# A change to a kernel

A Trainium2 kernel in raw Bass. Each change is traced through the code before it is run; then its result is given, and at the end why.

## The inputs

From the reference program:

~~~python
D_MODEL = 1024
BATCH = 1
SEQ = 512
DEPTH = 2
N_MIXERS = 2
HEAD_DIM = 64
A_Q_HEADS = 12
A_KV_HEADS = 4
A_GROUP = A_Q_HEADS // A_KV_HEADS
WINDOW = 128
BLOCK = 128
SPAN = BLOCK + 2 * WINDOW
B_HEADS = 12
GRID_W = 64
NB_ROWS_MAX = 8
NB_COLS = 16
MEM_HEADS = 4
MEM_LEN = 256
N_BUCKETS = 32
MAX_DISTANCE = 128
D_FF = -(-8 * D_MODEL // (3 * 256)) * 256
RMS_EPS = 1e-6
A_IN = (A_Q_HEADS + 2 * A_KV_HEADS + MEM_HEADS) * HEAD_DIM
B_IN = (3 * B_HEADS + MEM_HEADS) * HEAD_DIM
MIX_WIDTH = (A_Q_HEADS + MEM_HEADS) * HEAD_DIM
NEG = -1e30
DEPTH_2 = 1
CHUNK = 64
RWKV_HEAD_DIM = 64
RWKV_WIDTH = D_MODEL
RWKV_HEADS = RWKV_WIDTH // RWKV_HEAD_DIM
CONV_WIDTH = D_MODEL
CONV_KERNEL = 31
DECAY_LORA = D_MODEL // 16
A_LORA = D_MODEL // 16
V_LORA = D_MODEL // 32
G_LORA = D_MODEL // 8
D_FF_2 = -(-8 * D_MODEL // (3 * 256)) * 256
N_IN_COLS = 3 * RWKV_WIDTH + 2 * CONV_WIDTH + 2 * D_MODEL
LN_EPS = 1e-5
GN_EPS = 64e-5
_drawn_inputs = setup_inputs
def setup_inputs(seed=0):
    out = dict(first_inputs(seed))
    for name, value in second_inputs(seed + 1).items():
        if name != "x":
            out[name + "_2"] = value
    return out
def setup_inputs(seed=0):
    import zlib
    import numpy as np
    out = dict(_drawn_inputs(seed))
    spreads = {}
    factors = {'sink_a': 8.0,
     'post_ffn_norm_2': 3.04,
     'decay_w1_2': 3.373,
     'decay_w2_2': 3.676,
     'gn_w_2': 4.063,
     'gn_b_2': 48.262,
     'conv_b_2': 8.0,
     'conv_ln_b_2': 36.916,
     'conv_ln_w_2': 5.798}
    for name, (base, spread) in spreads.items():
        noise = np.random.default_rng([zlib.crc32(name.encode()), seed]).standard_normal(out[name].shape)
        drawn = base * np.exp(spread * noise) if base else spread * noise
        out[name] = __import__('jax').numpy.asarray(drawn.astype(out[name].dtype))
    for name, factor in factors.items():
        out[name] = (out[name] * factor).astype(out[name].dtype)
    return out
~~~

## The kernel

This version passes the check below. Parts that the changes do not touch are left out, as marked.

~~~python
import numpy as np
import concourse.bass as bass
from concourse import mybir
from contextlib import ExitStack
P = 128
D = 1024
KD = D // P
TOK = 512
NT = TOK // P
HD = 64
HEADS = 12
MEM = 256
# ... lines 13 to 15 left out
RH = D // HD
C = 64
NC = TOK // C
# ... lines 19 to 41 left out
    half = np.arange(P) // HD
# ... lines 43 to 45 left out
    half, exact = 16, 8
# ... lines 47 to 82 left out
M_STRICT, M_INCL, M_UP, M_LOW, M_EYE, M_CENTER = 0, 1, 2, 3, 9, 10
class Panel:
    def __init__(self, src, kc, scale=None, split=False, by_side=False):
        self.src, self.kc, self.scale, self.split, self.by_side = src, kc, scale, split, by_side
# ... lines 87 to 90 left out
def build(nc, t, out, scratch):
# ... lines 92 to 95 left out
    with ctx:
# ... lines 97 to 100 left out
        sg = Signals()
        base = 16512
        cursor = [base]
        def at(name, shape, offset, dt=f32):
            return nc.alloc_sbuf_tensor_at(name, shape, dt, offset=offset)
        def take(name, shape, dt=f32):
# ... lines 107 to 110 left out
        ident = take("ident", [P, P])
        head_ones = take("head_ones", [P, P])
        masks = take("masks", [P, 11, C])
# ... lines 114 to 143 left out
        h_off = cursor[0]
# ... lines 145 to 181 left out
        u_r, u_k, u_v, u_w, u_kk, u_b = (at(f"u_{n}", [P, KD, TOK], big + i * unit)
                                         for i, n in enumerate(("r", "k", "v", "w", "kk", "b")))
        x_hi = at("x_hi", [P, KD, TOK], big, f32r)
        x_lo = at("x_lo", [P, KD, TOK], big + unit, f32r)
        m_hi = at("m_hi", [P, KD, TOK], big, f32r)
        m_lo = at("m_lo", [P, KD, TOK], big + 2 * unit, f32r)
        ro = big + 6 * unit
# ... lines 189 to 195 stand in the diff
        state = at("state", [P, KD, HD], x_off + 24576)
        rk_stat = at("rk_stat", [P, 64], big + 98304)
        y_var = at("y_var", [P, 64], big + 98304 + 256)
        y_rstd = at("y_rstd", [P, 64], big + 98304 + 512)
        pick = [at("pick0", [P, 8, HD], big + 98304 + 768, f32r), at("pick1", [P, 8, HD], o_mem + 4096, f32r)]
        rows_hi = at("rows_hi", [P, TOK], x_off + 26624, f32r)
# ... lines 202 to 211 left out
        ps = ctx.enter_context(nc.psum_tensor("ps", [P, 8, 512], f32))
# ... lines 213 to 281 left out
        for which in RKV_ORDER:
# ... lines 283 to 309 left out
        def units(layer):
            lst = []
            for tile in range(8):
                for blk in range(NT):
                    for e in range(2):
                        u = {"tile": tile, "e": e, "blk": blk, "sink": None, "bias": None}
                        rows = slice(HD * e, HD * e + HD)
# ... lines 317 to 322 left out
                        elif layer == 0:
# ... lines 324 to 328 left out
                            c0 = (lo_k - blk + 1) * P
# ... lines 330 to 333 left out
                        else:
# ... lines 335 to 339 left out
                            c0 = s0 - (P * blk - 64)
# ... lines 341 to 352 left out
        def turned_out(eng, layer, i):
            of_act = [k for k in range(NU) if turned_by_act(k)]
            of_dve = [k for k in range(NU) if not turned_by_act(k)]
            if turned_by_act(i):
                eng.wait_ge(sg["pt_by_act"], layer * len(of_act) + of_act.index(i) + 1)
            else:
                eng.wait_ge(sg["pt_by_dve"], layer * len(of_dve) + of_dve.index(i) + 1)
        def turned_parts(u, i):
            rows = [m for _, m, _ in u["v"]]
# ... lines 362 to 380 left out
        def oldest_first(slots_of):
            taken, slots = {}, []
            for p in range(len(panels)):
                for i in slots_of(p):
                    taken.setdefault(i, p - 0.5 if p >= 8 else i - 8)
                slot = min(slots_of(p), key=lambda i: taken[i])
# ... lines 387 to 396 left out
        loaded_at, count = [], [0] * 4
        for p, pan in enumerate(panels):
            count[raw_slot[p]] += 80 if pan.by_side else 32 if pan.split else 16
            loaded_at.append(count[raw_slot[p]])
# ... lines 401 to 465 stand in the diff
        vec_loads = []
        i = 0
        while i < len(VECS):
            name = VECS[i]
            cnt = VECS.count(name)
            if name == "r_k_2":
                rows = t[name][0].rearrange("(c e) n -> c (e n)", e=2)
            else:
                a = t[name] if len(t[name].shape) == 2 else t[name][0]
                rows = a.rearrange("v (c p) -> (v c) p", p=P)
# ... lines 476 to 762 left out
                    nc.gpsimd.tensor_tensor(wk["triT"][:, j % 2, hs, :], wk["lab_eye"][:, hs, :],
                                            masks[:, M_UP:M_UP + 1, :].broadcast_to([P, 8, C]), ALU.mult
                                            ).then_inc(sg["triT_first"], 1)
# ... lines 766 to 791 left out
        def _(act):
# ... lines 793 to 795 left out
            def link(ins):
                own[0] += 1
                ins.then_inc(sg["act_own"], 1)
                act.wait_ge(sg["act_own"], own[0])
# ... lines 800 to 825 left out
            def rows_high(bank, j0, j1):
                act.wait_ge(sg["head_rows_clear"], 2)
                nc.scalar.activation(rows_hi[0:16, j0 * P:j1 * P], ps[0:16, bank, j0 * P:j1 * P], ACT.Copy
                                     ).then_inc(sg["rows_hi"], 1)
# ... lines 830 to 1157 left out
            def decay_of(c):
                act.wait_ge(sg["w_sig"], KD)
                act.wait_ge(sg["rk_kept"], 1)
# ... lines 1161 to 1167 left out
                nc.scalar.activation(decay_end[:, c, :], cum[:, :, C - 1], ACT.Exp, scale=-DECAY).then_inc(sg["decay"], 1)
            def staged(i, b):
                if i >= 2:
                    act.wait_ge(sg[f"z_out{i % 2}"], 16 * (i // 2))
                nc.scalar.activation(z_t[i % 2], ps[:, b, :], ACT.Copy).then_inc(bank_free[b], 1)
            def beside(i):
                if i == 2:
                    mean()
                if i == 5:
                    for c in range(KD):
                        act.wait_ge(sg["conv_centered"], c + 1)
                        nc.scalar.activation(u_w[:, c, :], u_kk[:, c, :], ACT.Square).then_inc(sg["conv_sq"], 1)
# ... lines 1180 to 1192 left out
                if i == max(W_SLOTS):
                    act.wait_ge(sg["rk_sums"], KD)
                    nc.scalar.activation(rk_stat[:, :], ps[:, 7, 0:8 * KD], ACT.Copy).then_inc(sg["rk_kept"], 1)
# ... lines 1196 to 1203 left out
            for i, b in groups("conv_out"):
                staged(2 * KD + i, b)
                beside(2 * KD + i)
            act.wait_ge(sg["x_out"], 16)
            for par in range(2):
# ... lines 1209 to 1239 stand in the diff
            nc.scalar.activation(y_var[:, 48:64], ps[:, Y_SUM_BANK, 0:16], ACT.Sqrt, scale=1.0 / HD, bias=eps[:, 2:3]
                                 ).then_inc(sg["y_std"], 1)
            act.wait_ge(sg["y_rows"], 1)
            rows_high(Y_ROW_BANK, 3, 4)
            for c in range(KD):
                act.wait_ge(sg["t_ready"], n["t"] + c + 1)
                nc.scalar.activation(h_hi[:, c, :], u_r[:, c, :], ACT.Copy).then_inc(hh, 1)
# ... lines 1247 to 1257 left out
            for c, b in groups("rwkv_out"):
                act.wait_ge(sg["t_ready"], n["t"] + c + 1)
                nc.scalar.activation(m_hi[:, c, :], u_kk[:, c, :], ACT.Copy).then_inc(hh, 1)
# ... lines 1261 to 1268 left out
        def _(dve):
            n = {"rms": 0, "spread": 0, "hid": 0, "step": 0, "post": 0, "gate": 0, "pre": 0, "scaled": 0}
            own = [0]
            def link(ins):
                own[0] += 1
                ins.then_inc(sg["dve_own"], 1)
                dve.wait_ge(sg["dve_own"], own[0])
            def rstd(blocks=NT, first=0):
                n["rms"] += 1
                dve.wait_ge(sg["std_ready"], n["rms"])
                nc.vector.reciprocal(tok_stat[:, 1, first:blocks], tok_stat[:, 0, first:blocks]).then_inc(sg["row_ready"], 1)
# ... lines 1280 to 1282 left out
            def sum_squares(sq, count=KD - 1):
                for c in range(count):
                    n["post"] += 1
                    dve.wait_ge(sg["post_sq"], n["post"])
                    if c:
                        dve.wait_ge(sg["sum_step"], n["step"])
                        nc.vector.tensor_tensor(sq[:, 0, :], sq[:, 0, :], sq[:, c, :], ALU.add).then_inc(sg["sum_step"], 1)
# ... lines 1290 to 1337 left out
            def sum_pre(c):
                n["pre"] += 1
                dve.wait_ge(sg["pre_sq"], n["pre"])
                if c:
# ... lines 1342 to 1344 left out
                    ins = nc.vector.tensor_tensor(o, pre_sq[:, c, :], a, ALU.add)
# ... lines 1346 to 1372 left out
            def joint_in_halves(post, version, late_gain):
# ... lines 1374 to 1378 left out
                def scale(c, half):
                    part = cols_of(half)
# ... lines 1381 to 1572 left out
            def bias_beside():
# ... lines 1574 to 1577 left out
                for k in range(5 * (done[0] - 11), min(5 * (done[0] - 10), 3 * HEADS)):
                    h2, ty = k // 3, k % 3
                    ins = nc.vector.tensor_tensor(
# ... lines 1581 to 1649 left out
            for i in range(3 * KD):
# ... lines 1651 to 1654 left out
                nc.vector.scalar_tensor_tensor(u[:, c, 1:TOK], ps[:, g % 4, 0:TOK - 1], vec("mu_rkv_2", c, which),
                                               u[:, c, 1:TOK], ALU.mult, ALU.add).then_inc(bank_free[g % 4], 1)
                conv(6)
            conv(len(conv_steps))
            def add_up(src, ready):
                acc = ps[:, 6, :]
                for c in range(1, KD):
# ... lines 1662 to 1664 left out
                    ins = nc.vector.tensor_tensor(o, src[:, c, :], a, ALU.add)
                    if c < KD - 1:
                        link(ins)
                ins.then_inc(sg["conv_sum"], 1)
# ... lines 1669 to 1720 left out
            nc.vector.memset(state[:, :, :], 0.0).then_inc(sg["state_clear"], 1)
            dve.wait_ge(sg["w_sig"], KD)
            for row in (rows_hi, rows_lo):
                nc.vector.tensor_scalar(row[:, :], u_r[:, 0, :], 0.0, None, ALU.mult).then_inc(sg["head_rows_clear"], 1)
# ... lines 1725 to 1776 stand in the diff
                dve.wait_ge(hh, parts_before(10) + c + 1)
                nc.vector.tensor_tensor(h_lo[:, c, :], u_r[:, c, :], h_hi[:, c, :].bitcast(f32), ALU.subtract
                                        ).then_inc(hl, 1)
            def low_of_merged(c):
                dve.wait_ge(hh, parts_before(11) + c + 1)
                nc.vector.tensor_tensor(m_lo[:, c, :], u_kk[:, c, :], m_hi[:, c, :].bitcast(f32), ALU.subtract
                                        ).then_inc(hl, 1)
            dve.wait_ge(sg["y_std"], 2)
            nc.vector.reciprocal(y_rstd[:, 48:64], y_var[:, 48:64]).then_inc(sg["y_rec"], 1)
            dve.wait_ge(sg["rows_hi"], 5)
# ... lines 1787 to 1811 left out
            for c in range(KD):
# ... lines 1813 to 1819 left out
                nc.vector.tensor_tensor(u_kk[:, c, :], u_kk[:, c, :], u_b[:, c, :], ALU.add).then_inc(sg["t_ready"], 1)
# ... lines 1821 to 1827 left out
            for half in range(2):
                spread()
                part = cols_of(half)
                for c in range(KD + 1):
# ... lines 1832 to 1836 left out
                    if c % 2 == 1:
                        dve.wait_ge(sg["post_scaled"], base + KD * half + c)
                        x = x_res[:, c - 1, part]
                        nc.vector.tensor_tensor(x, x, h_out[:, c - 1, part], ALU.add).then_inc(sg["x_new_dve"], 1)
# ... lines 1841 to 1847 left out
        def _(pe):
            n = {"sum": 0, "hid": 0, "post": 0, "t": 0, "copies": 0, "sq": 0, "step": 0, "out": 0, "pre": 0}
            def chunk_sums(src, first, last, blocks=NT):
                for j in range(blocks):
                    ins = nc.tensor.matmul(ps[:, 4, j:j + 1], src[:, j * P:(j + 1) * P], ones_col[:, 0:1],
# ... lines 1853 to 2260 left out
            def beside(i):
# ... lines 2262 to 2281 left out
                for c in W_SLOTS.get(i, ()):
                    pre_w(c)
            project("z", between={i: (lambda i=i: beside(i)) for i in range(2 * KD)})
            project("conv_out", between={i: (lambda i=i: beside(2 * KD + i)) for i in range(KD)})
            pe.wait_ge(*reader[0])
            pe.wait_ge(sg["w_sig"], KD)
# ... lines 2288 to 2295 stand in the diff
                two = pick[c // 4][:, 2 * (c % 4):2 * (c % 4) + 2, :].rearrange("p e n -> p (e n)")
# ... lines 2297 to 2311 stand in the diff
                            dst = ps[:, banks[e], c * C:(c + 1) * C]
                            if kind == "v":
                                work = [(1 - cb, u_v[rows, c, tokens(i, cb)], masks[rows, M_CENTER, :]) for cb in range(2)]
                            elif kind == "bk":
                                work = [(block, src[rows, c, tokens(*i)], masks[rows, M_EYE, :])
                                        for src, block in ((u_b, i[1]), (u_k, 1 - i[1]))]
                            elif kind == "labT":
# ... lines 2319 to 2423 stand in the diff
                    pe.wait_ge(sg["t_ready"], T_GATE + c - 1)
                else:
                    bank_clear(pe, GATE_BANKS[c])
                nc.tensor.matmul(ps[:, GATE_BANKS[c % 2], :], g2[:, c * P:(c + 1) * P], lora_g[:, :], start=True, stop=True
# ... lines 2428 to 2430 left out
            pe.wait_ge(sg["y_sq"], NC)
# ... lines 2432 to 2437 left out
            pe.wait_ge(sg["y_rec"], 2)
# ... lines 2439 to 2447 left out
            for c in range(KD + 3):
                if c < KD:
                    if c >= 2:
                        pe.wait_ge(sg["y_scaled"], c - 1)
                    spread_of_heads(c, Y_SPREAD_BANKS[c % 2]).then_inc(sg["y_spread"], 1)
# ... lines 2453 to 2494 left out
    for name, shape in (("tvec", (HEADS, 16, 512)), ("rpb_rows", (16, 8 * (HEADS * 8 * 31 + 16) + 16)), ("x", (P, KD, TOK)), ("z", (2 * KD, P, TOK)),
                        ("conv", (KD, P, TOK))):
# ... lines 2497 to 2501 left out
~~~

## The check

Each version is built for the chip and then run in the instruction-level simulator with its race detector on. The run must end, and the outputs must be finite and agree with the reference within bounds. A version can fail by a data race, a semaphore race, a deadlock, NaN or inf, wrong values, a read of memory that it has not written, or a refusal by the build. The simulator fills memory that was never written with NaN and refuses most reads of bytes that still belong to an earlier tile.

## Change 1, to the kernel above

~~~diff
--- before.py
+++ after.py
@@ -189,7 +189,7 @@
         wk = {}
         for n, shape, o in (("lab_eye", [P, RH, C], h_off), ("triT", [P, 2, RH, C], h_off + 4096),
                             ("tri", [P, RH, C], h_off + 12288), ("z", [P, RH, C], h_off + 16384),
-                            ("lak", [P, RH, C], h_off + 20480), ("xx", [P, 2, RH, C], h_off + 24576),
+                            ("lak", [P, RH, C], h_off + 20480), ("xx", [P, 2, 2, 8, C], h_off + 24576),
                             ("mrbk", [P, 2, 2, RH, C], x_off), ("bk", [P, 2, RH, C], x_off + 16384),
                             ("uv", [P, 2, 2, RH, C], big + 3 * unit)):
             wk[n] = at("wk_" + n, shape, o)
@@ -401,65 +401,88 @@
         def freed(eng, g):
             eng.wait_ge(bank_free[g % 4], g // 4 + 1)
         LEVELS = 5
-        def inverse(j):
-            first = [[("labT", j), ("lakT", j)], [("v", j)], [("mr", (j, 0))], [("tri_first", j)]]
+        SIDE_OF_Z = (None, None, "second", "both", "second", "both")
+        SIDE_OF_TURN = (None, "second", "first", "first", "first", "first")
+        def bit_of(colour, h):
+            first, second = h >> 1 & 1, h >> 2 & 1
+            return {None: 0, "first": first, "second": second, "both": first ^ second}[colour]
+        def place(colour, h):
+            first, second, e = h >> 1 & 1, h >> 2 & 1, h & 1
+            column = {None: h % 8, "second": 2 * first + e}.get(colour, 2 * second + e)
+            return bit_of(colour, h), slice(column * C, column * C + C)
+        def four_ways(colour, half):
+            heads = range(8 * half, 8 * half + 8)
+            if colour is None:
+                return [(h, cb) for h in heads for cb in range(2)]
+            stay, cross = ([h for h in heads if bit_of(colour, h) == b] for b in range(2))
+            return [(h, cb) for pair in zip(stay, cross) for h in pair for cb in range(2)]
+        def placed(colour, tile, slot):
+            two = ps[:, 2 * slot:2 * slot + 2, 0:4 * C]
+            if colour is None:
+                return [(tile, ps[:, 2 * slot, :].rearrange("p (h n) -> p h n", n=C))]
+            if colour == "second":
+                return [(tile.rearrange("p (b k) n -> p b k n", b=2), two.rearrange("p b (k n) -> p b k n", n=C))]
+            if colour == "first":
+                return [(tile.rearrange("p (q b k) n -> p b q (k n)", b=2, k=2), two.rearrange("p b (q m) -> p b q m", q=2))]
+            pairs = tile.rearrange("p (g k) n -> p g k n", k=2)
+            return [(pairs[:, (slice(0, 4, 3), slice(1, 3))[b]], two[:, b, :].rearrange("p (g k n) -> p g k n", g=2, k=2))
+                    for b in range(2)]
+        def xx_slot(h):
+            return 4 * (h & 1) + 2 * (h >> 3) + (h >> 1 & 1)
+        def halves_of(kind, *key):
+            return [(kind, key + (half,)) for half in range(2)]
+        def turns(j, l):
+            if l == LEVELS:
+                return halves_of("triT", j, l)
+            return [(kind, (j, l, half)) for half in range(2) for kind in ("tri", "triT")]
+        products = []
+        for j in range(NC // 2):
+            products += [("labT", j), ("lakT", j)]
+            if j == 0:
+                products += [("v", j), ("mr", (j, 0)), ("mr", (j, 1))] + halves_of("tri_first", j)
+                beside = {1: [("bk", (0, 0))], 2: [("bk", (0, 1))], 3: [], 4: []}
+                after = {}
+            else:
+                x0, u0, ys0, x1, u1, ys1 = [(k, i) for i in (2 * j - 2, 2 * j - 1) for k in ("x", "u", "ys")]
+                products += [x0, ("v", j), ("mr", (j, 0)), ("mr", (j, 1)), u0] + halves_of("tri_first", j)
+                bk0, bk1 = ([("bk", (j - 1, cb))] if j > 1 else [] for cb in range(2))
+                products += bk0
+                beside = {1: [ys0], 2: [x1], 3: [u1], 4: [ys1]}
+                after = {1: [("rows", 0)] if j == NC // 2 - 1 else [], 2: bk1, 3: [("sums", j - 2)] if j >= 2 else []}
+            beside[LEVELS] = [("lv", j)]
             for l in range(1, LEVELS + 1):
-                first.append([("z", (j, l))])
-                first.append([("tri", (j, l)), ("triT", (j, l))] if l < LEVELS else [("triT", (j, l))])
-            return first
-        def chain(j):
-            return [(k, i) for i in (2 * j, 2 * j + 1) for k in ("x", "u", "ys")]
-        products = []
-        for j in range(NC // 2 + 1):
-            here = inverse(j) if j < NC // 2 else []
-            beside = {}
-            if j < NC // 2:
-                beside = {2: [("mr", (j, 1))], 4: [], 12: [("lv", j)]}
-            if j == NC // 2 - 1:
-                beside[6] = [("rows", 0)]
-            if 2 <= j < NC // 2:
-                beside[8] = [("sums", j - 2)]
-            if j:
-                if j < NC // 2:
-                    after = (0, 3, 5, 7, 9, 11)
-                    for k, p in zip(after, chain(j - 1)):
-                        beside[k] = beside.get(k, []) + [p]
-                    beside[4] = [("bk", (j - 1, 0)), ("bk", (j - 1, 1))]
-                else:
-                    x0, u0, ys0, x1, u1, ys1 = chain(j - 1)
-                    products += [x0, ("bk", (j - 1, 0)), u0, ("bonus", 0), ("sums", 2), ys0, ("bonus", 1), x1,
-                                 ("bonus", 2), ("bonus", 3), u1, ("rstd", 0), ys1]
-            for k, group in enumerate(here):
-                products += group + beside.get(k, [])
+                products += halves_of("z", j, l) + beside[l] + turns(j, l) + after.get(l, [])
+        x0, u0, ys0, x1, u1, ys1 = [(k, i) for i in (NC - 2, NC - 1) for k in ("x", "u", "ys")]
+        products += [x0, ("bk", (NC // 2 - 1, 0)), u0, ("bonus", 0), ("sums", 2), ys0,
+                     ("bonus", 1), x1, ("bonus", 2), ("bonus", 3), u1, ("rstd", 0), ys1]
         product_at = {p: m for m, p in enumerate(products)}
-        assert products[-1] == ("ys", NC - 1)
-        def no_state(kind, i, half):
-            return kind == "ys" and i == NC - 1 and half == 1
+        assert len(product_at) == len(products)
+        def slot_of(m):
+            return (m - len(products)) % 4
+        def parts_of(product):
+            if product[0] in ("tri_first", "z", "tri", "triT", "x") or product == ("ys", NC - 1):
+                return (0,)
+            return (0, 1)
+        done_at, out_at, before_at = {}, {}, []
+        total, outs = 0, [0] * 8
+        for m, product in enumerate(products):
+            before_at.append(tuple(outs[2 * slot_of(m) + part] for part in range(2)))
+            for part in parts_of(product):
+                total += 1
+                outs[2 * slot_of(m) + part] += 1
+                done_at[product, part] = total
+                out_at[product, part] = outs[2 * slot_of(m) + part]
+        bank_out = [sg[f"bank_out{i}"] for i in range(8)]
         def bank_clear(eng, bank):
-            uses = [m for m in range(len(products)) if m % 4 == bank // 2 and not no_state(*products[m], bank % 2)]
-            eng.wait_ge(bank_out[bank], len(uses))
+            eng.wait_ge(bank_out[bank], outs[bank])
         def side(block):
             return slice(64 * block, 64 * block + 64)
-        def parts(kind, half, i, bank):
-            hs = slice(8 * half, 8 * half + 8)
-            src = ps[:, bank, :].rearrange("p (h n) -> p h n", n=C)
-            if kind == "u":
-                return [(wk["uv"][side(i % 2), i // 2 % 2, i % 2, hs, :], src[side(i % 2)])]
-            if kind == "tri":
-                return [(wk["tri"][:, hs, :], src)]
-            if kind == "triT":
-                return [(wk["triT"][:, i[0] % 2, hs, :], src)]
-            if kind == "lv":
-                return [(wk["xx"][:, i % 2, hs, :], src)]
-            if kind == "bk":
-                return [(wk["bk"][:, i[1], half::2, :], src)]
-            return [(wk["uv"][side(1 - cb), i % 2, cb, half::2, :], src[side(1 - cb)]) for cb in range(2)]
-        bank_out = [sg[f"bank_out{i}"] for i in range(8)]
-        def half_out(eng, kind, i, half):
-            if no_state(kind, i, half):
-                return
+        def written(eng, product, part=0):
+            eng.wait_ge(sg["product_done"], done_at[product, part])
+        def half_out(eng, kind, i, part=0):
             m = product_at[(kind, i)]
-            eng.wait_ge(bank_out[2 * (m % 4) + half], m // 4 + 1)
+            if part in parts_of((kind, i)):
+                eng.wait_ge(bank_out[2 * slot_of(m) + part], out_at[(kind, i), part])
         def product_out(eng, kind, i):
             half_out(eng, kind, i, 0)
             half_out(eng, kind, i, 1)
@@ -1209,31 +1232,55 @@
                 act.wait_ge(sg[f"z_out{par}"], 16 * 3 * KD // 2)
             nc.scalar.activation(eps[:, 7:8], eps[:, 0:1], ACT.Sqrt)
             for m, (kind, i) in enumerate(products):
-                for half in range(2):
-                    bank = 2 * (m % 4) + half
-                    if kind == "ys" and half == 0:
-                        act.wait_ge(sg["product_done"], 2 * m + 1)
-                        y = ps[:, bank, :].rearrange("p (c n) -> p c n", n=C)
-                        nc.scalar.activation(u_k[:, :, i * C:(i + 1) * C], y, ACT.Square).then_inc(sg["y_sq"], 1)
-                        nc.scalar.activation(u_r[:, :, i * C:(i + 1) * C], y, ACT.Copy).then_inc(bank_out[bank], 1)
+                slot = slot_of(m)
+                for part in parts_of((kind, i)):
+                    bank = 2 * slot + part
+                    product = (kind, i)
+                    src = ps[:, bank, :].rearrange("p (h n) -> p h n", n=C)
+                    if kind == "ys" and part == 0:
+                        written(act, product)
+                        nc.scalar.activation(u_k[:, :, i * C:(i + 1) * C], src, ACT.Square).then_inc(sg["y_sq"], 1)
+                        nc.scalar.activation(u_r[:, :, i * C:(i + 1) * C], src, ACT.Copy).then_inc(bank_out[bank], 1)
                     if kind == "rows":
-                        act.wait_ge(sg["product_done"], 2 * m + half + 1)
-                        rows_high(bank, 2 * half, 2 * half + 2)
+                        written(act, product, part)
+                        rows_high(bank, 2 * part, 2 * part + 2)
                     if kind == "sums":
-                        act.wait_ge(sg["product_done"], 2 * m + half + 1)
-                        k = 16 * i + 8 * half
+                        written(act, product, part)
+                        k = 16 * i + 8 * part
                         nc.scalar.activation(y_var[:, k:k + 8], ps[:, bank, 0:8], ACT.Copy).then_inc(bank_out[bank], 1)
-                        if i == 2 and half == 1:
+                        if i == 2 and part == 1:
                             product_out(act, "sums", 2)
                             nc.scalar.activation(y_var[:, 0:48], y_var[:, 0:48], ACT.Sqrt, scale=1.0 / HD, bias=eps[:, 2:3]
                                                  ).then_inc(sg["y_std"], 1)
                     if kind == "rstd":
-                        act.wait_ge(sg["product_done"], 2 * m + half + 1)
+                        written(act, product, part)
                         product_out(act, "bonus", 3)
-                        rows_high(bank, 2 * half, 2 + half)
-                    if kind in ("v", "bk", "triT", "lv", "u") or (kind == "tri" and half == 1):
-                        act.wait_ge(sg["product_done"], 2 * m + half + 1)
-                        for dst, src in parts(kind, half, i, bank):
+                        rows_high(bank, 2 * part, 2 + part)
+                    if kind == "v":
+                        written(act, product, part)
+                        for cb in range(2):
+                            ins = nc.scalar.activation(wk["uv"][side(1 - cb), i % 2, cb, part::2, :], src[side(1 - cb)], ACT.Copy)
+                        ins.then_inc(bank_out[bank], 1)
+                    if kind == "bk":
+                        written(act, product, part)
+                        nc.scalar.activation(wk["bk"][:, i[1], part::2, :], src, ACT.Copy).then_inc(bank_out[bank], 1)
+                    if kind == "lv":
+                        written(act, product, part)
+                        nc.scalar.activation(wk["xx"][:, i % 2, part, :, :], src, ACT.Copy).then_inc(bank_out[bank], 1)
+                    if kind == "u":
+                        written(act, product, part)
+                        dst = wk["uv"][side(i % 2), i // 2 % 2, i % 2, :, :].rearrange("p (f q k) n -> p q f (k n)", f=2, q=2)
+                        nc.scalar.activation(dst[:, part], ps[side(i % 2), bank, :].rearrange("p (f m) -> p f m", f=2), ACT.Copy
+                                             ).then_inc(bank_out[bank], 1)
+                    if kind == "triT":
+                        j, l, half = i
+                        written(act, product)
+                        for dst, src in placed(SIDE_OF_TURN[l], wk["triT"][:, j % 2, 8 * half:8 * half + 8, :], slot):
+                            ins = nc.scalar.activation(dst, src, ACT.Copy)
+                        ins.then_inc(bank_out[bank], 1)
+                    if kind == "tri" and i[2] == 1:
+                        written(act, product)
+                        for dst, src in placed(SIDE_OF_Z[i[1]], wk["tri"][:, 8:16, :], slot):
                             ins = nc.scalar.activation(dst, src, ACT.Copy)
                         ins.then_inc(bank_out[bank], 1)
             act.wait_ge(sg["y_sums"], 1)
@@ -1725,52 +1772,58 @@
             for i in range(2):
                 nc.vector.tensor_copy(pick[i][:, :, :], ident[:, 8 * i:8 * i + 8].unsqueeze(2).broadcast_to([P, 8, HD])
                                       ).then_inc(sg["pick_ready"], 1)
-            def heads(bank, r):
-                return ps[r, bank, :].rearrange("p (h n) -> p h n", n=C)
-            def mask(i, r):
-                return masks[r, i:i + 1, :].broadcast_to([r.stop - r.start, 8, C])
+            def heads(bank):
+                return ps[:, bank, :].rearrange("p (h n) -> p h n", n=C)
+            def mask(i, shape):
+                m = masks[:, i:i + 1, :]
+                return (m if len(shape) == 3 else m.unsqueeze(1)).broadcast_to(shape)
             dve.wait_ge(sg["state_clear"], 1)
             for m, (kind, i) in enumerate(products):
-                for half in range(2):
-                    hs = slice(8 * half, 8 * half + 8)
-                    bank = 2 * (m % 4) + half
-                    whole = slice(0, P)
-                    if kind in ("labT", "lakT", "mr", "tri_first", "z"):
-                        dve.wait_ge(sg["product_done"], 2 * m + half + 1)
-                        mk, dst = {"labT": (M_STRICT, wk["lab_eye"][:, half::2, :]), "lakT": (M_STRICT, wk["lak"][:, half::2, :]),
-                                   "tri_first": (M_LOW, wk["tri"][:, hs, :])}.get(kind, (None, None))
+                slot = slot_of(m)
+                for part in parts_of((kind, i)):
+                    bank = 2 * slot + part
+                    product = (kind, i)
+                    if kind in ("labT", "lakT", "mr"):
+                        written(dve, product, part)
+                        mk, dst = {"labT": (M_STRICT, wk["lab_eye"][:, part::2, :]), "lakT": (M_STRICT, wk["lak"][:, part::2, :])
+                                   }.get(kind, (M_INCL, None))
                         if kind == "mr":
-                            mk, dst = M_INCL, wk["mrbk"][:, i[0] % 2, i[1], half::2, :]
-                        if kind == "z":
-                            mk, dst = M_LOW + i[1], wk["z"][:, hs, :]
-                        nc.vector.tensor_tensor(dst, heads(bank, whole), mask(mk, whole), ALU.mult).then_inc(bank_out[bank], 1)
-                    elif kind == "tri" and half == 0:
-                        dve.wait_ge(sg["product_done"], 2 * m + 1)
-                        for dst, src in parts(kind, 0, i, bank):
+                            dst = wk["mrbk"][:, i[0] % 2, i[1], part::2, :]
+                        nc.vector.tensor_tensor(dst, heads(bank), mask(mk, [P, 8, C]), ALU.mult).then_inc(bank_out[bank], 1)
+                    elif kind in ("tri_first", "z"):
+                        half = i[-1]
+                        hs = slice(8 * half, 8 * half + 8)
+                        colour, mk, tile = ((None, M_LOW, wk["tri"]) if kind == "tri_first" else
+                                            (SIDE_OF_Z[i[1]], M_LOW + i[1], wk["z"]))
+                        written(dve, product)
+                        for dst, src in placed(colour, tile[:, hs, :], slot):
+                            ins = nc.vector.tensor_tensor(dst, src, mask(mk, list(dst.shape)), ALU.mult)
+                        ins.then_inc(bank_out[bank], 1)
+                    elif kind == "tri" and i[2] == 0:
+                        written(dve, product)
+                        for dst, src in placed(SIDE_OF_Z[i[1]], wk["tri"][:, 0:8, :], slot):
                             ins = nc.vector.tensor_copy(dst, src)
                         ins.then_inc(bank_out[bank], 1)
                     elif kind == "x":
-                        dve.wait_ge(sg["product_done"], 2 * m + half + 1)
-                        if half == 0:
-                            product_out(dve, "lv", i // 2)
-                        r = side(i % 2)
-                        x = wk["xx"][r, i // 2 % 2, half::2, :]
-                        nc.vector.tensor_tensor(x, heads(bank, r), x, ALU.add).then_inc(bank_out[bank], 1)
+                        written(dve, product)
+                        product_out(dve, "lv", i // 2)
+                        x = wk["xx"][:, i // 2 % 2, i % 2, :, :].rearrange("p (e k) n -> p e (k n)", e=2)
+                        nc.vector.tensor_tensor(x, ps[:, 2 * slot:2 * slot + 2, 0:4 * C], x, ALU.add).then_inc(bank_out[bank], 1)
                     elif kind in ("rows", "rstd"):
-                        dve.wait_ge(sg["rows_hi"], half + (1 if kind == "rows" else 3))
-                        c0, c1 = 2 * half * P, (3 * P if (kind, half) == ("rstd", 1) else 2 * (half + 1) * P)
+                        dve.wait_ge(sg["rows_hi"], part + (1 if kind == "rows" else 3))
+                        c0, c1 = 2 * part * P, (3 * P if (kind, part) == ("rstd", 1) else 2 * (part + 1) * P)
                         nc.vector.tensor_tensor(rows_lo[0:16, c0:c1], ps[0:16, bank, c0:c1],
                                                 rows_hi[0:16, c0:c1].bitcast(f32), ALU.subtract).then_inc(bank_out[bank], 1)
                     elif kind == "bonus":
-                        dve.wait_ge(sg["product_done"], 2 * m + half + 1)
-                        v = u_v[:, 2 * i + half, :]
+                        written(dve, product, part)
+                        v = u_v[:, 2 * i + part, :]
                         nc.vector.tensor_tensor(v, v, ps[:, bank, :], ALU.mult).then_inc(bank_out[bank], 1)
-                        if i == 1 and half == 1:
+                        if i == 1 and part == 1:
                             dve.wait_ge(sg["y_std"], 1)
                             nc.vector.reciprocal(y_rstd[:, 0:48], y_var[:, 0:48]).then_inc(sg["y_rec"], 1)
-                    elif kind == "ys" and half == 1 and not no_state(kind, i, half):
-                        dve.wait_ge(sg["product_done"], 2 * m + 2)
-                        link(nc.vector.tensor_tensor(state[:, :, :], state[:, :, :], heads(bank, whole), ALU.add))
+                    elif kind == "ys" and part == 1:
+                        written(dve, product, part)
+                        link(nc.vector.tensor_tensor(state[:, :, :], state[:, :, :], heads(bank), ALU.add))
                         nc.vector.tensor_tensor(state[:, :, :], state[:, :, :], decay_end[:, :, i:i + 1].broadcast_to([P, KD, HD]),
                                                 ALU.mult).then_inc(bank_out[bank], 1)
             def low_of_y(c):
@@ -2288,8 +2341,6 @@
             pe.wait_ge(sg["b_tilde"], KD)
             pe.wait_ge(sg["k_tilde"], KD)
             all_freed("conv_out")
-            def tile_of(h):
-                return slice((h % 8) * C, (h % 8 + 1) * C)
             def tokens(j, cb):
                 return slice((2 * j + cb) * C, (2 * j + cb + 1) * C)
             def spread_of_heads(c, bank):
@@ -2297,15 +2348,12 @@
                 nc.tensor.matmul(ps[:, bank, :], two, rows_hi[:, :], start=True, stop=False)
                 return nc.tensor.matmul(ps[:, bank, :], two, rows_lo[:, :], start=False, stop=True)
             for m, (kind, i) in enumerate(products):
-                banks = (2 * (m % 4), 2 * (m % 4) + 1)
-                if kind in ("v", "bk", "labT", "lakT", "mr", "x"):
-                    if m >= 4:
-                        for bank in banks:
-                            pe.wait_ge(bank_out[bank], m // 4)
-                    if kind == "x":
-                        pe.wait_ge(sg["state_clear"], 1)
-                        if i:
-                            half_out(pe, "ys", i - 1, 1)
+                slot = slot_of(m)
+                banks = (2 * slot, 2 * slot + 1)
+                for bank, count in zip(banks, before_at[m]):
+                    if count:
+                        pe.wait_ge(bank_out[bank], count)
+                if kind in ("v", "bk", "labT", "lakT", "mr"):
                     for c in range(KD):
                         for e in range(2):
                             rows = side(e)
@@ -2319,105 +2367,128 @@
                                 work = [(cb, u_b[rows, c, tokens(i, cb)], u_kk[rows, c, tokens(i, cb)]) for cb in range(2)]
                             elif kind == "lakT":
                                 work = [(1 - cb, u_k[rows, c, tokens(i, cb)], u_kk[rows, c, tokens(i, cb)]) for cb in range(2)]
-                            elif kind == "mr":
+                            else:
                                 work = [(block, src[rows, c, tokens(*i)], u_r[rows, c, tokens(*i)])
                                         for src, block in ((u_b, i[1]), (u_k, 1 - i[1]))]
-                            else:
-                                work = [(i % 2, u_kk[rows, c, i * C:(i + 1) * C], state[rows, c, :])]
                             for block, lhs, rhs in work:
                                 last = nc.tensor.matmul(dst[side(block)], lhs, rhs, start=True, stop=True)
                             if c == KD - 1:
                                 last.then_inc(sg["product_done"], 1)
-                    continue
-                for half in range(2):
-                    if no_state(kind, i, half):
-                        continue
-                    bank = banks[half]
-                    if m >= 4:
-                        pe.wait_ge(bank_out[bank], m // 4)
-                    h_of = range(8 * half, 8 * half + 8)
-                    both = [(h, cb) for h in h_of for cb in range(2)]
-                    if kind == "tri_first":
-                        pe.wait_ge(sg["lab_eye"], 2 * i + 2)
-                        for h, cb in both:
-                            last = nc.tensor.matmul(ps[side(cb), bank, tile_of(h)], wk["lab_eye"][side(cb), h, :],
-                                                    masks[side(cb), M_EYE, :], start=True, stop=True)
-                    elif kind == "z":
-                        j, l = i
-                        half_out(pe, *(("tri_first", j) if l == 1 else ("tri", (j, l - 1))), half)
-                        for h, cb in both:
-                            last = nc.tensor.matmul(ps[side(cb), bank, tile_of(h)], wk["lab_eye"][side(cb), h, :],
-                                                    wk["tri"][side(cb), h, :], start=True, stop=True)
-                    elif kind in ("tri", "triT"):
-                        j, l = i
-                        half_out(pe, "z", i, half)
+                elif kind == "x":
+                    pe.wait_ge(sg["state_clear"], 1)
+                    if i:
+                        half_out(pe, "ys", i - 1, 1)
+                    for column in range(4):
+                        for e in range(2):
+                            for second in range(2):
+                                h = 8 * (column // 2) + 4 * second + 2 * (column % 2) + e
+                                last = nc.tensor.matmul(ps[side(i % 2 ^ second), banks[e], column * C:(column + 1) * C],
+                                                        u_kk[side(e), h // 2, i * C:(i + 1) * C], state[side(e), h // 2, :],
+                                                        start=True, stop=True)
+                    last.then_inc(sg["product_done"], 1)
+                elif kind == "u":
+                    j, cb = i // 2, i % 2
+                    product_out(pe, "x", i)
+                    for half in range(2):
+                        half_out(pe, "triT", (j, LEVELS, half))
+                    for column in range(8):
+                        for second in range(2):
+                            h = 8 * (column // 4) + 4 * second + column % 4
+                            r = side(cb ^ second)
+                            last = nc.tensor.matmul(ps[side(cb), banks[second], column * C:(column + 1) * C],
+                                                    wk["triT"][r, j % 2, h, :], wk["xx"][r, j % 2, cb, xx_slot(h), :],
+                                                    start=True, stop=True)
+                            if column == 7:
+                                last.then_inc(sg["product_done"], 1)
+                elif kind == "lv":
+                    product_out(pe, "lakT", i)
+                    product_out(pe, "v", i)
+                    for column in range(8):
+                        for cb in range(2):
+                            for second in range(2):
+                                h = 8 * (column // 2 % 2) + 4 * second + 2 * (column % 2) + column // 4
+                                r = side(1 - cb)
+                                last = nc.tensor.matmul(ps[side(cb ^ second), banks[cb], column * C:(column + 1) * C],
+                                                        wk["lak"][r, h, :], wk["uv"][r, i % 2, cb, h, :], start=True, stop=True)
+                            if column == 7:
+                                last.then_inc(sg["product_done"], 1)
+                elif kind == "tri_first":
+                    j, half = i
+                    pe.wait_ge(sg["lab_eye"], 2 * j + 2)
+                    for h, cb in four_ways(None, half):
+                        b, column = place(None, h)
+                        last = nc.tensor.matmul(ps[side(cb), banks[b], column], wk["lab_eye"][side(cb), h, :],
+                                                masks[side(cb), M_EYE, :], start=True, stop=True)
+                    last.then_inc(sg["product_done"], 1)
+                elif kind in ("z", "tri", "triT"):
+                    j, l, half = i
+                    colour = SIDE_OF_TURN[l] if kind == "triT" else SIDE_OF_Z[l]
+                    if kind == "z":
+                        half_out(pe, *(("tri_first", (j, half)) if l == 1 else ("tri", (j, l - 1, half))))
+                    else:
+                        half_out(pe, "z", i)
                         if l == 1:
                             pe.wait_ge(sg["triT_first"], 2 * j + half + 1)
                         else:
-                            half_out(pe, "triT", (j, l - 1), half)
-                        for h, cb in both:
-                            a, b = wk["triT"][side(cb), j % 2, h, :], wk["z"][side(cb), h, :]
-                            if kind == "triT":
-                                a, b = b, a
-                            last = nc.tensor.matmul(ps[side(cb), bank, tile_of(h)], a, b, start=True, stop=True)
-                    elif kind == "lv":
-                        if half == 0:
-                            product_out(pe, "lakT", i)
-                            product_out(pe, "v", i)
-                        for h, cb in both:
-                            last = nc.tensor.matmul(ps[side(cb), bank, tile_of(h)], wk["lak"][side(1 - cb), h, :],
-                                                    wk["uv"][side(1 - cb), i % 2, cb, h, :], start=True, stop=True)
-                    elif kind == "u":
-                        j, cb = i // 2, i % 2
-                        if half == 0:
-                            product_out(pe, "x", i)
-                        half_out(pe, "triT", (j, LEVELS), half)
-                        for h in h_of:
-                            last = nc.tensor.matmul(ps[side(cb), bank, tile_of(h)], wk["triT"][side(cb), j % 2, h, :],
-                                                    wk["xx"][side(cb), j % 2, h, :], start=True, stop=True)
-                    elif kind == "rows":
-                        pe.wait_ge(sg["rk_kept"], 1)
-                        for t4 in (2 * half, 2 * half + 1):
-                            last = nc.tensor.matmul(ps[0:16, bank, t4 * P:(t4 + 1) * P], rk_stat[:, 16 * t4:16 * t4 + 16],
-                                                    ident[:, :], start=True, stop=True)
-                    elif kind == "rstd":
-                        pe.wait_ge(sg["y_rec"], 1)
-                        for t4 in ((0, 1), (2,))[half]:
-                            last = nc.tensor.matmul(ps[0:16, bank, t4 * P:(t4 + 1) * P], y_rstd[:, 16 * t4:16 * t4 + 16],
-                                                    ident[:, :], start=True, stop=True)
-                    elif kind == "bonus":
-                        if half == 0:
-                            pe.wait_ge(sg["pick_ready"], 2)
-                            product_out(pe, "rows", 0)
-                        last = spread_of_heads(2 * i + half, bank)
-                    elif kind == "sums":
-                        if half == 0:
-                            pe.wait_ge(sg["y_sq"], 2 * i + 2)
-                        for c in range(4 * half, 4 * half + 4):
-                            last = nc.tensor.matmul(ps[:, bank, 2 * (c % 4):2 * (c % 4) + 2], u_k[:, c, i * P:(i + 1) * P],
-                                                    head_ones[:, 0:P:HD], start=True, stop=True)
-                    else:
-                        j, cb = i // 2, i % 2
-                        if half == 0:
-                            product_out(pe, "mr", (j, cb))
-                            for c in range(KD):
-                                for e in range(2):
-                                    nc.tensor.matmul(ps[side(e), bank, c * C:(c + 1) * C], state[side(e), c, :],
-                                                     u_r[side(e), c, i * C:(i + 1) * C], start=(c == 0), stop=False)
-                            product_out(pe, "u", i)
-                            product_out(pe, "v", j)
+                            half_out(pe, "triT", (j, l - 1, half))
+                    for h, cb in four_ways(colour, half):
+                        b, column = place(colour, h)
+                        at_z = side(cb ^ bit_of(SIDE_OF_Z[l], h))
+                        z, triT = wk["z"][at_z, h, :], wk["triT"][at_z, j % 2, h, :]
+                        if kind == "z":
+                            dst, lhs, rhs = at_z, wk["lab_eye"][side(cb), h, :], wk["tri"][side(cb), h, :]
+                        elif kind == "tri":
+                            dst, lhs, rhs = side(cb), triT, z
                         else:
-                            product_out(pe, "bk", (j, cb))
+                            dst, lhs, rhs = side(cb ^ bit_of(SIDE_OF_Z[l], h) ^ b), z, triT
+                        last = nc.tensor.matmul(ps[dst, banks[b], column], lhs, rhs, start=True, stop=True)
+                    last.then_inc(sg["product_done"], 1)
+                elif kind == "ys":
+                    j, cb = i // 2, i % 2
+                    product_out(pe, "mr", (j, cb))
+                    for c in range(KD):
+                        for e in range(2):
+                            nc.tensor.matmul(ps[side(e), banks[0], c * C:(c + 1) * C], state[side(e), c, :],
+                                             u_r[side(e), c, i * C:(i + 1) * C], start=(c == 0), stop=False)
+                    product_out(pe, "u", i)
+                    product_out(pe, "v", j)
+                    for h in range(RH):
+                        c, e = h // 2, h % 2
+                        last = nc.tensor.matmul(ps[side(e), banks[0], c * C:(c + 1) * C], wk["uv"][:, j % 2, cb, h, :],
+                                                wk["mrbk"][:, j % 2, cb, h, :], start=False, stop=(c == KD - 1))
+                    last.then_inc(sg["product_done"], 1)
+                    if 1 in parts_of((kind, i)):
+                        product_out(pe, "bk", (j, cb))
                         for h in range(RH):
                             c, e = h // 2, h % 2
-                            dst = ps[side(e), bank, c * C:(c + 1) * C]
-                            if half == 1:
-                                last = nc.tensor.matmul(dst, wk["bk"][:, cb, h, :], wk["uv"][:, j % 2, cb, h, :],
-                                                        start=True, stop=True)
-                            else:
-                                last = nc.tensor.matmul(dst, wk["uv"][:, j % 2, cb, h, :], wk["mrbk"][:, j % 2, cb, h, :],
-                                                        start=False, stop=(c == KD - 1))
-                    last.then_inc(sg["product_done"], 1)
+                            last = nc.tensor.matmul(ps[side(e), banks[1], c * C:(c + 1) * C], wk["bk"][:, cb, h, :],
+                                                    wk["uv"][:, j % 2, cb, h, :], start=True, stop=True)
+                        last.then_inc(sg["product_done"], 1)
+                else:
+                    for part in range(2):
+                        bank = banks[part]
+                        if kind == "rows":
+                            pe.wait_ge(sg["rk_kept"], 1)
+                            for t4 in (2 * part, 2 * part + 1):
+                                last = nc.tensor.matmul(ps[0:16, bank, t4 * P:(t4 + 1) * P], rk_stat[:, 16 * t4:16 * t4 + 16],
+                                                        ident[:, :], start=True, stop=True)
+                        elif kind == "rstd":
+                            pe.wait_ge(sg["y_rec"], 1)
+                            for t4 in ((0, 1), (2,))[part]:
+                                last = nc.tensor.matmul(ps[0:16, bank, t4 * P:(t4 + 1) * P], y_rstd[:, 16 * t4:16 * t4 + 16],
+                                                        ident[:, :], start=True, stop=True)
+                        elif kind == "bonus":
+                            if part == 0:
+                                pe.wait_ge(sg["pick_ready"], 2)
+                                product_out(pe, "rows", 0)
+                            last = spread_of_heads(2 * i + part, bank)
+                        else:
+                            if part == 0:
+                                pe.wait_ge(sg["y_sq"], 2 * i + 2)
+                            for c in range(4 * part, 4 * part + 4):
+                                last = nc.tensor.matmul(ps[:, bank, 2 * (c % 4):2 * (c % 4) + 2], u_k[:, c, i * P:(i + 1) * P],
+                                                        head_ones[:, 0:P:HD], start=True, stop=True)
+                        last.then_inc(sg["product_done"], 1)
             pe.wait_ge(sg["g2_loaded"], 16)
             def gate(c):
                 if c >= 2:
~~~

### Trace

1. Hunks in order.
   - `wk["xx"]` becomes [P, 2, 2, 8, C].
   - The product list is rebuilt. `tri_first`, `z`, `tri`, `triT` are keyed per half. `slot_of`, `parts_of`, `done_at`, `out_at`, `before_at` and `placed` are new, and `bank_out`/`product_done` counts come from tables.
   - ACT evacuation is rewritten by kind (`v`, `bk`, `lv`, `u`, `triT`, `tri` half 1).
   - DVE evacuation is rewritten; `heads` and `mask` get new signatures.
   - PE issue is rewritten: `x`, `u`, `lv`, `z`, `tri`, `triT` choose bank and partition side from head bits.

2. Space. `xx` was 2·16·64·4 = 8192 bytes and is now 2·2·8·64·4 = 8192 at the same offset. No neighbour moves.

3. Product list, NC = 8, so j runs 0..3. Per j there are 2 + 1 + 2 + 2 starters, 10 `z`, 4·4 + 2 turns and one `lv`: 36, or 144 in all. Three chains add 18. `bk` adds 2 at j=0, 2 at j=2 and 2 at j=3. `rows` adds 1, `sums` 2, the tail 13. Total 184, divisible by 4, so the first product is in slot 0 and the last in slot 3. Duplicate keys? `bk` gives (0,·), (1,·), (2,·), then (3,0); each is unique, so `assert len(product_at) == len(products)` holds.

4. Are `product_done` counts in PE order? For `v`-like kinds, `if c == KD - 1` increments for e=0, then e=1. For `lv`, column 7 increments after cb 0, then cb 1; for `u`, after second 0, then 1. `ys` increments part 0, then part 1 except for chunk 7. `x`, `tri_first`, `z`, `tri` and `triT` increment once, matching `parts_of`. The Trainium skill states that matmuls complete in program order, so cumulative counts identify products.

5. Can a one-part product using both banks lose its odd bank early? `x` increments only `bank_out[2*slot]`. The next product in that slot runs `for bank, count in zip(banks, before_at[m])` and waits on both banks, so the even count covers the odd bank. At the tail `bank_clear` tests one bank only. Last users are slot 0 `bonus 3`, slot 1 `u 7`, slot 2 `rstd`, slot 3 `ys 7` (even bank) and `bonus 2` (odd bank). Each odd bank's last user has its own part 1. The question closes there.

6. Semaphore race: DVE and ACT both increment the even `bank_out` (`tri` half 0 against half 1, for example). Two increments of one bank are separated by the PE wait on `before_at`, then a later `product_done`. Each (product, part) is incremented exactly once.

7. Sides of the inverse. `z` at level l lies on cb ^ Z[l], and `tri` returns to cb. `triT` lands on cb ^ Z[l] ^ T[l], which must equal cb ^ Z[l+1]. Level 1: none ^ second = second. Level 2: second ^ first = both. Level 3: both ^ first = second. Level 4: second ^ first = both. Level 5: both ^ first = second, and `u` reads `r = side(cb ^ second)`. All match, and both operands of each matmul start on the same partitions.

8. Two row tiles into one bank × quadrant? For `z`, bank b takes row cb to side cb ^ b; `tri` takes at_z to at_z ^ b; `triT` the same with its own b. For `x`, bank e has only rows e. For `lv`, bank cb has only rows 1-cb. For `u`, bank `second` has only rows cb ^ second. In each of these products every bank × quadrant is therefore fed by one row tile, which the skill's PSUM collision rule requires of matmuls of one tiling mode with nothing ordering them.

9. Evacuation views.
   - "second": head 4b+k sits in bank b, column k; `(b k)` agrees.
   - "first": head 4q+2b+k sits in column 2q+k; `(q b k)` against `(q m)`, m = 128, agrees.
   - "both": bank 0 has pairs 0 and 3, `slice(0, 4, 3)`; bank 1 has pairs 1 and 2; columns are 2·second + e, in that order.
   
   All 256 columns on both sides are written before being read. Patterns have at most three free dims, and `mask` broadcasts to [P,2,4,64] or [P,2,2,64].

10. In "both", DVE issues two instructions and only the last increments. Could the increment precede the first's reads or writes? The skill gives VectorE as strict FIFO and says the next op does not start until the pipe empties, so the later completion covers the first.

11. `xx` layout. `lv` column c gives h&1 = c//4, h>>3 = c//2%2, h>>1&1 = c%2, so `xx_slot(h)` = c. `x` bank e, column c gives 4e + c, which `"p (e k) n -> p e (k n)"` reproduces. Sides are cb ^ second in both. `u` writes heads 8f+4q+k with q = part, matching its columns. `product_out(dve, "lv", i // 2)` precedes the in-place add; `u` then waits on `x` and both `triT` halves.

12. Buffer reuse.
    - `z` and `tri` overwrites follow `product_done` of later PE work than their last reads, and ACT's `triT` overwrites follow `product_done` of the product that reads the old `triT` last. `tri_first` at j+1 by DVE follows ACT's `tri` half 1 through `z` level 5.
    - `uv`, `xx`, `mrbk` and `triT` alternate by j%2; chain j-2 ends in iteration j-1.
    - `bk` holds one chain per cb: `bk (1,0)` at j=2 comes after `ys 0` at j=1, `bk (1,1)` after `ys 1`.
    - `u_k` squares for chunk i are written after `ys i`, behind `bk` for that chunk.

13. `bk (0,·)` is now written during j=0, earlier than before, at x_off+16384. ACT reaches it after `act.wait_ge(sg["x_out"], 16)` and after PE passed `all_freed("conv_out")` and `k_tilde`. Other earlier tenants of those bytes are in left-out lines.

14. Deadlock. Every `half_out` names an earlier product: `z` needs `tri` of l-1, `x` needs the previous `ys` part 1 (0..6 all have it), `ys 0` needs `bk (0,0)`. `sums 0` needs y_sq 2, after `ys 0` and `ys 1`; `sums 2` needs 6, after `ys 5`. `rstd` needs `y_rec` from `bonus 1`, whose `y_std` comes from `sums 2`. All run forward.

15. GPSIMD: `triT_first` still counts 2j + half + 1. Its `triT` overwrite follows `labT(j)` if it reads fresh `lab_eye`, and PE finished `u` of chain j-2 before `labT(j)`. Its own waits are left out, including whether any names an old key.

16. No fault found on the printed lines. The riskiest new access is `x` reading two PSUM banks under one semaphore, closed by the PE waiting on both counts in `before_at[m]`. Left-out GPSIMD waits and masks remain the residual risk. The forecast is that the version passes.

Verdict before the run: it passes the check (chance of passing: 86 in 100).

### Result

The version passed the check. It also gave the right result on a Trainium2 chip.

## Why change 1 passed

A near version failed with a data race:

~~~text
RaceCondition: Single-core race (core 0)
WRITE(u_b_119) without proper synchronization with prior op READ(u_b_119) which is PE instruction #11148, but this WRITE is only synchronized with PE instructions through #11131. The current op is SDMA packets on HWDGE queue of SP (qSPDynamicHW) engines 0,1,2,3,4,5,6,7,8,9,10,11,12,13,14,15 (#352 on engine 0).
Prior Instruction I-22980 :  PE Matmult wait:S[bank_out3]>=12 out=[dt.float32@ps_set+263168:[[4096, 64], [1, 64]]] in=[dt.float32@masks_51_set+576:[[704, 64], [1, 64]], dt.float32@u_b_119_set+448:[[4096, 64], [1, 64]]] start_tensor_calc=True stop_tensor_calc=True tile_size=(64, 64) tile_position=(0, 64) 
[cut]
~~~

From that version to this one:

~~~diff
--- before.py
+++ after.py
@@ -454,5 +454,5 @@
                 products += halves_of("z", j, l) + beside[l] + turns(j, l) + after.get(l, [])
         x0, u0, ys0, x1, u1, ys1 = [(k, i) for i in (NC - 2, NC - 1) for k in ("x", "u", "ys")]
-        products += [x0, ("bk", (NC // 2 - 1, 0)), u0, ("bk", (NC // 2 - 1, 1)), ("bonus", 0), ("sums", 2), ys0,
+        products += [x0, ("bk", (NC // 2 - 1, 0)), u0, ("bonus", 0), ("sums", 2), ys0,
                      ("bonus", 1), x1, ("bonus", 2), ("bonus", 3), u1, ("rstd", 0), ys1]
         product_at = {p: m for m, p in enumerate(products)}
~~~

The near version broke in the chunk-end product `bk`, whose matmuls read `u_b`. Only `ys` part 1 consumes it, and `("ys", NC - 1)` has part 0 alone, so `bk (3, 1)` would feed nothing. The passing tail emits only `("bk", (NC // 2 - 1, 0))`.

The near version also had `("bk", (NC // 2 - 1, 1))` after `u0`. The message names that matmul. It reads `masks` and `u_b` at offset 448 = 7·64, chunk 7. Its `tile_position=(0, 64)` fits `block = i[1] = 1` with e = 0. It waits on `bank_out3`, which is slot 1 of that 185-product list: (174 − 185) mod 4 = 1.

A DMA on the SP queue then overwrites `u_b` while ordered only through PE #11131, before this read, #11148. The 16 `u` matmuls stand between `bk (3, 0)` and the extra one, so #11131 is likely at or near the end of `bk (3, 0)`. The SP wait is left out, so that is not certain.

The rule comes from the message: a DMA overwriting bytes must be ordered after every PE read of them. Omitting the useless product removes the late read.

The trace in hindsight. The forecast was right, but no step closed the risk the near version shows. Step 3 counted `(3,0)` as the last `bk` (184 products, recounted) without asking why `(3,1)` is absent or who later overwrites `u_b`.

Step 10: "the next op does not start until the pipe empties" is too strong: the same page says a next op that is not held starts earlier. Strict FIFO is stated on the PSUM and TensorE pages, not on that one.

Step 12: "behind `bk` for that chunk" is untrue for chunk 7, which has no `bk`.

Steps 13 and 15 rest partly on left-out lines; the pass settles their doubts for the checker, and the correct chip result agrees. Step 16's riskiest access was not the one that broke the near version.

To carry over. When a product schedule is reordered, check for each product near the end that something consumes it, and that whatever next overwrites its operands is ordered after its last read, not merely after an earlier product.
